# A change to a kernel

A Trainium2 kernel in Tile. Each change is traced through the code before it is run; then its result is given, and at the end why.

## The reference

~~~python
import math
import jax, jax.numpy as jnp
from jax import lax
import numpy as np
D_MODEL = 1024
BATCH = 1
SEQ = 1024
DEPTH = 2
N_A_LAYERS = DEPTH // 2
N_B_LAYERS = DEPTH - N_A_LAYERS
GLA_HEADS = 4
GLA_DK = D_MODEL // 2
GLA_DV = D_MODEL
GLA_HK = GLA_DK // GLA_HEADS
GLA_HV = GLA_DV // GLA_HEADS
GLA_GATE_RANK = 16
GLA_GATE_NORM = 16.0
GLA_CHUNK = 64
DIFF_HEADS = 8
DIFF_HD = D_MODEL // (2 * DIFF_HEADS)
DIFF_VD = 2 * DIFF_HD
DIFF_QK = DIFF_HEADS * 2 * DIFF_HD
DIFF_V = DIFF_HEADS * DIFF_VD
Q_BLOCK = 128
ROPE_THETA = 10000.0
D_FF = 2816
CONV_WIDTH = 3
EPS = 1e-6
kernel_name = 'yoco_gla_diffattn_convffn'
def rmsnorm(x, w):
    xf = x.astype(jnp.float32)
    y = xf * lax.rsqrt(jnp.mean(xf * xf, axis=-1, keepdims=True) + EPS)
    return (y * w.astype(jnp.float32)).astype(x.dtype)
def rope_tables(seq):
    pos = jnp.arange(seq, dtype=jnp.float32)
    inv = ROPE_THETA ** (-jnp.arange(0, DIFF_HD, 2, dtype=jnp.float32) / DIFF_HD)
    f = pos[:, None] * inv[None, :]
    emb = jnp.concatenate([f, f], axis=-1)
    return jnp.cos(emb), jnp.sin(emb)
def apply_rope(x, cos, sin):
    c = cos[None, :, None, None, :]
    s = sin[None, :, None, None, :]
    x1, x2 = jnp.split(x, 2, axis=-1)
    rot = jnp.concatenate([-x2, x1], axis=-1)
    return (x.astype(jnp.float32) * c + rot.astype(jnp.float32) * s).astype(x.dtype)
def gla_mix(h, w_qkvg, w_gk1, w_gk2, b_gk, onorm_w, w_o):
    B, S, _ = h.shape
    C = GLA_CHUNK
    N = S // C
    proj = h @ w_qkvg
    q, k, v, g = jnp.split(proj, [GLA_DK, 2 * GLA_DK, 2 * GLA_DK + GLA_DV], axis=-1)
    gk = jax.nn.log_sigmoid(((h @ w_gk1) @ w_gk2 + b_gk).astype(jnp.float32)) / GLA_GATE_NORM
    def heads_k(t):
        return t.astype(jnp.float32).reshape(B, N, C, GLA_HEADS, GLA_HK).transpose(0, 3, 1, 2, 4)
    q = heads_k(q) * (GLA_HK ** -0.5)
    k = heads_k(k)
    gk = heads_k(gk)
    v = v.astype(jnp.float32).reshape(B, N, C, GLA_HEADS, GLA_HV).transpose(0, 3, 1, 2, 4)
    b = jnp.cumsum(gk, axis=3)
    b_last = b[:, :, :, -1:, :]
    q_in = q * jnp.exp(b)
    k_in = k * jnp.exp(-b)
    k_end = k * jnp.exp(b_last - b)
    causal = jnp.tril(jnp.ones((C, C), dtype=bool))
    scores = jnp.einsum('bhncd,bhnjd->bhncj', q_in, k_in)
    scores = jnp.where(causal, scores, 0.0)
    o_intra = jnp.einsum('bhncj,bhnje->bhnce', scores, v)
    contrib = jnp.einsum('bhncd,bhnce->bhnde', k_end, v)
    decay = jnp.exp(b_last[:, :, :, 0, :])
    def step(state, inp):
        d, c = inp
        return d[..., None] * state + c, state
    init = jnp.zeros((B, GLA_HEADS, GLA_HK, GLA_HV), jnp.float32)
    _, s_prev = lax.scan(step, init, (jnp.moveaxis(decay, 2, 0), jnp.moveaxis(contrib, 2, 0)))
    s_prev = jnp.moveaxis(s_prev, 0, 2)
    o_inter = jnp.einsum('bhncd,bhnde->bhnce', q_in, s_prev)
    o = (o_intra + o_inter).transpose(0, 2, 3, 1, 4).reshape(B, S, GLA_HEADS, GLA_HV)
    o = rmsnorm(o.astype(h.dtype), onorm_w).reshape(B, S, GLA_DV)
    o = o * jax.nn.silu(g)
    return o @ w_o
def shared_kv(h, kv_norm_w, w_kv, cos, sin):
    B, S, _ = h.shape
    kv = rmsnorm(h, kv_norm_w) @ w_kv
    k, v = jnp.split(kv, [DIFF_QK], axis=-1)
    k = apply_rope(k.reshape(B, S, DIFF_HEADS, 2, DIFF_HD), cos, sin)
    v = v.reshape(B, S, DIFF_HEADS, DIFF_VD)
    return k, v
def diff_attn(h, k_sh, v_sh, w_q, lam_p, subln_w, w_o, lam_init, cos, sin):
    B, S, _ = h.shape
    q = apply_rope((h @ w_q).reshape(B, S, DIFF_HEADS, 2, DIFF_HD), cos, sin)
    lp = lam_p.astype(jnp.float32)
    lam = jnp.exp(jnp.sum(lp[0] * lp[1])) - jnp.exp(jnp.sum(lp[2] * lp[3])) + lam_init
    nqb = S // Q_BLOCK
    qb = jnp.moveaxis(q.reshape(B, nqb, Q_BLOCK, DIFF_HEADS, 2, DIFF_HD), 1, 0)
    kpos = jnp.arange(S)
    scale = DIFF_HD ** -0.5
    def block(args):
        qblk, i = args
        s = jnp.einsum('bqhcd,bkhcd->bhcqk', qblk, k_sh).astype(jnp.float32) * scale
        qpos = i * Q_BLOCK + jnp.arange(Q_BLOCK)
        mask = kpos[None, :] <= qpos[:, None]
        s = jnp.where(mask[None, None, None], s, -jnp.inf)
        p = jax.nn.softmax(s, axis=-1)
        a = p[:, :, 0] - lam * p[:, :, 1]
        return jnp.einsum('bhqk,bkhe->bqhe', a.astype(v_sh.dtype), v_sh)
    o = lax.map(block, (qb, jnp.arange(nqb)))
    o = jnp.moveaxis(o, 0, 1).reshape(B, S, DIFF_HEADS, DIFF_VD)
    o = rmsnorm(o, subln_w) * (1.0 - lam_init)
    return o.reshape(B, S, DIFF_V) @ w_o
def conv_ffn(h, w_in, conv_w, conv_b, w_out):
    S = h.shape[1]
    u = h @ w_in
    up = jnp.pad(u, ((0, 0), (CONV_WIDTH - 1, 0), (0, 0)))
    c = sum(up[:, j:j + S, :] * conv_w[j] for j in range(CONV_WIDTH)) + conv_b
    a, g = jnp.split(c, 2, axis=-1)
    return (jax.nn.silu(g) * a) @ w_out
def setup_inputs(seed: int = 0) -> dict:
    key = jax.random.key(seed)
    ks = jax.random.split(key, 24)
    def nrm(k, shape, scale):
        return jax.random.normal(k, shape, jnp.float32) * scale
    def gain(k, shape):
        return 1.0 + 0.02 * jax.random.normal(k, shape, jnp.float32)
    D = D_MODEL
    return {
        'x': nrm(ks[0], (BATCH, SEQ, D), 1.0),
        'attn_norm_w': gain(ks[1], (DEPTH, D)),
        'ffn_norm_w': gain(ks[2], (DEPTH, D)),
        'gla_w_qkvg': nrm(ks[3], (N_A_LAYERS, D, 2 * GLA_DK + 2 * GLA_DV), D ** -0.5),
        'gla_w_gk1': nrm(ks[4], (N_A_LAYERS, D, GLA_GATE_RANK), D ** -0.5),
        'gla_w_gk2': nrm(ks[5], (N_A_LAYERS, GLA_GATE_RANK, GLA_DK), GLA_GATE_RANK ** -0.5),
        'gla_b_gk': nrm(ks[6], (N_A_LAYERS, GLA_DK), 0.1),
        'gla_onorm_w': gain(ks[7], (N_A_LAYERS, GLA_HV)),
        'gla_w_o': nrm(ks[8], (N_A_LAYERS, GLA_DV, D), GLA_DV ** -0.5),
        'kv_norm_w': gain(ks[9], (D,)),
        'w_kv': nrm(ks[10], (D, DIFF_QK + DIFF_V), D ** -0.5),
        'diff_w_q': nrm(ks[11], (N_B_LAYERS, D, DIFF_QK), D ** -0.5),
        'diff_lambda': nrm(ks[12], (N_B_LAYERS, 4, DIFF_HD), 0.1),
        'diff_subln_w': gain(ks[13], (N_B_LAYERS, DIFF_VD)),
        'diff_w_o': nrm(ks[14], (N_B_LAYERS, DIFF_V, D), DIFF_V ** -0.5),
        'ffn_w_in': nrm(ks[15], (DEPTH, D, 2 * D_FF), D ** -0.5),
        'ffn_conv_w': nrm(ks[16], (DEPTH, CONV_WIDTH, 2 * D_FF), CONV_WIDTH ** -0.5),
        'ffn_conv_b': nrm(ks[17], (DEPTH, 2 * D_FF), 0.02),
        'ffn_w_out': nrm(ks[18], (DEPTH, D_FF, D), D_FF ** -0.5),
        'final_norm_w': gain(ks[19], (D,)),
    }
def reference(x, attn_norm_w, ffn_norm_w, gla_w_qkvg, gla_w_gk1, gla_w_gk2, gla_b_gk, gla_onorm_w, gla_w_o,
              kv_norm_w, w_kv, diff_w_q, diff_lambda, diff_subln_w, diff_w_o,
              ffn_w_in, ffn_conv_w, ffn_conv_b, ffn_w_out, final_norm_w):
    S = x.shape[1]
    cos, sin = rope_tables(S)
    h = x
    k_sh = None
    v_sh = None
    for l in range(DEPTH):
        if l == N_A_LAYERS:
            k_sh, v_sh = shared_kv(h, kv_norm_w, w_kv, cos, sin)
        a_in = rmsnorm(h, attn_norm_w[l])
        if l < N_A_LAYERS:
            h = h + gla_mix(a_in, gla_w_qkvg[l], gla_w_gk1[l], gla_w_gk2[l], gla_b_gk[l], gla_onorm_w[l], gla_w_o[l])
        else:
            j = l - N_A_LAYERS
            lam_init = 0.8 - 0.6 * math.exp(-0.3 * l)
            h = h + diff_attn(a_in, k_sh, v_sh, diff_w_q[j], diff_lambda[j], diff_subln_w[j], diff_w_o[j], lam_init, cos, sin)
        h = h + conv_ffn(rmsnorm(h, ffn_norm_w[l]), ffn_w_in[l], ffn_conv_w[l], ffn_conv_b[l], ffn_w_out[l])
    return rmsnorm(h, final_norm_w)
_drawn_inputs = setup_inputs
def setup_inputs(seed=0):
    import zlib
    import numpy as np
    out = dict(_drawn_inputs(seed))
    spreads = {}
    factors = {'ffn_norm_w': 2.716,
     'gla_onorm_w': 3.798,
     'kv_norm_w': 3.954,
     'diff_subln_w': 5.78,
     'final_norm_w': 2.83}
    for name, (base, spread) in spreads.items():
        noise = np.random.default_rng([zlib.crc32(name.encode()), seed]).standard_normal(out[name].shape)
        drawn = base * np.exp(spread * noise) if base else spread * noise
        out[name] = __import__('jax').numpy.asarray(drawn.astype(out[name].dtype))
    for name, factor in factors.items():
        out[name] = (out[name] * factor).astype(out[name].dtype)
    return out
~~~

## The kernel

This version passes the check below. Parts that the changes do not touch are left out, as marked.

~~~python
import math
from collections import deque
from contextlib import ExitStack
import concourse.bass as bass
import concourse.tile as tile
from concourse import mybir
from concourse._compat import with_exitstack
F32 = mybir.dt.float32
F32R = mybir.dt.float32r
BF16 = mybir.dt.bfloat16
AF = mybir.ActivationFunctionType
ALU = mybir.AluOpType
AX = mybir.AxisListType
P = 128
S = 1024
D = 1024
ND = D // P
NB = S // P
HALF = 512
EPS = 1e-6
GH, GK, GV, GR = 4, 128, 256, 16
AH, HD, VD = 8, 64, 128
DFF = 2816
NF = DFF // P
NSLOT = 44
T256 = 7
WIN = 4
LASTF = 3
VGP = 4
OGP = 4
LAM_INIT = 0.8 - 0.6 * math.exp(-0.3 * 1)
NEG = -3.0e38
# ... lines 33 to 59 left out
):
    nc = tc.nc
    PE, ACT, DVE, POOL = nc.tensor, nc.scalar, nc.vector, nc.gpsimd
    const = ctx.enter_context(tc.tile_pool(name="const", bufs=1))
    up = ctx.enter_context(tc.tile_pool(name="up", bufs=NSLOT))
    sm = ctx.enter_context(tc.tile_pool(name="sm", bufs=3))
    pp = ctx.enter_context(tc.tile_pool(name="pp", bufs=8, space=bass.MemoryType.PSUM))
    dram = ctx.enter_context(tc.tile_pool(name="dram", bufs=1, space=bass.MemoryType.DRAM))
    count = [0]
    def uid(s):
        count[0] += 1
        return f"{s}_{count[0]}"
    def U(name, dt=F32):
        return up.tile([P, 1026], dt, tag="u", name=uid(name))[:, 0:1024]
    def rawtile(name):
        return up.tile([P, 1024], F32, tag="raw", name=uid(name), bufs=4)
    def PS(name):
        return pp.tile([P, 512], F32, tag="p", name=uid(name))
    def H(hf):
        return slice(hf * HALF, (hf + 1) * HALF)
    def tt(eng, o, a, b, op):
        eng.tensor_tensor(out=o, in0=a, in1=b, op=op)
    def stt(eng, o, a, s, b, op0, op1):
        eng.scalar_tensor_tensor(out=o, in0=a, scalar=s, in1=b, op0=op0, op1=op1)
    def lo_of(eng, lo, x, hi, scale=1.0):
        stt(eng, lo, x, scale, hi.bitcast(F32), ALU.mult, ALU.subtract)
    ctx.enter_context(tc.manual_schedule(engines={PE.engine, ACT.engine, nc.sync.engine}))
    ACT.preload_act_table_set("natural_log_exp_and_others")
    gains_sb = const.tile([P, 6, ND], F32, name="gains_sb")
    nc.sync.dma_start(gains_sb, gains.rearrange("p (g d) -> p g d", g=6))
    ones = const.tile([P, P], F32, name="ones")
    POOL.memset(ones, 1.0)
    nhalf = const.tile([P, NB], F32, name="nhalf")
    POOL.memset(nhalf, -0.5)
    def gain(g, d):
        return gains_sb[:, g, d:d + 1]
# ... lines 96 to 103 left out
    def plan_ffn(l):
        for i in range(NF):
            plan.append((w_in[l, i], w_in[l, NF + i], "pair"))
    plan_ffn(0)
    def plan_v(c):
        for j in range(4):
            plan.append((w_v[c * 4 + j], (G_KV, 2 * j, 2)))
# ... lines 111 to 120 left out
    LOADS, AHEAD, WENG = 3, 2, DVE
    def emit_load():
        src, *g = plan[nxt[0]]
        nxt[0] += 1
        raw = rawtile("raw")
        nc.sync.dma_start(raw, src)
        if g[-1] == "pair":
            raw = raw, rawtile("raw")
            nc.sync.dma_start(raw[1], g[0])
        loaded.append((raw, g[-1]))
# ... lines 131 to 156 left out
    def halves(x, name, eng=None):
        t = U(name, F32R)
        ACT.activation(t[:, H(0)], x, AF.Copy)
        if eng is POOL:
            tt(POOL, t[:, H(1)], x, t[:, H(0)].bitcast(F32), ALU.subtract)
        else:
            lo_of(DVE, t[:, H(1)], x, t[:, H(0)])
        return t
# ... lines 165 to 183 left out
    def emit_piece():
        ready.append(next(pair[0]))
    def prefetch(n, eng=None):
        while len(ready) < n and (pair or loaded or nxt[0] < len(plan)):
            emit_split(eng)
        while nxt[0] < len(plan) and (not loaded if plan[nxt[0]][-1] == "pair" else
                                      len(loaded) + len(ready) < max(n, LOADS)):
            emit_load()
    def take():
        prefetch(1)
        r = ready.popleft()
        prefetch(AHEAD)
        return r
    def proj_half(w, X, hf, ps=None, ks=range(ND)):
        wh, wl = (t.rearrange("p (k n) -> p k n", k=ND) for t in w)
        o = PS("pf") if ps is None else ps
        for k in ks:
            xh, xl = X[k]
            PE.matmul(o, wh[:, k], xh[:, H(hf)], start=(k == 0), stop=False)
            PE.matmul(o, wl[:, k], xh[:, H(hf)], start=False, stop=False)
            PE.matmul(o, wh[:, k], xl[:, H(hf)], start=False, stop=(k == ND - 1))
        return o
    def proj_F(w, X):
        return [proj_half(w, X, hf) for hf in range(2)]
    def rsqrt_small(y, ssq_ps, n, width, eps=None):
        m = sm.tile([P, NB], F32, tag="rs_m", name=uid("rs_m"))[:, 0:width]
        t = sm.tile([P, NB], F32, tag="rs_t", name=uid("rs_t"))[:, 0:width]
        y0 = sm.tile([P, NB], F32, tag="rs_y", name=uid("rs_y"))[:, 0:width]
# ... lines 212 to 220 left out
    def bcast_rows(col8, hf):
        ps = PS("rb")
        for b in range(4):
            c = col8[:, 4 * hf + b:4 * hf + b + 1]
            PE.matmul(ps[:, b * P:(b + 1) * P], c.broadcast_to([P, P]), ident, start=True, stop=True)
        return ps
    def split(x, scale=1.0, eng=DVE):
        xh = U("xh", F32R)
        xl = U("xl", F32R)
        ACT.activation(xh, x, AF.Copy, scale=scale)
        if eng is POOL:
            tt(POOL, xl, x, xh.bitcast(F32), ALU.subtract)
        else:
            lo_of(DVE, xl, x, xh, scale)
        return xh, xl
    class Norm:
        pool_adds = ND - 1
        def __init__(self, g=None, want_split=True):
            self.X, self.n, self.g, self.want = [], 0, g, want_split
        def add(self, x):
            d = self.n
            self.n += 1
            if self.want:
                self.X.append(split(x, scale=1.0 if self.g is None else gain(self.g, d)))
            if d == 0:
                self.acc = U("ssq")
                ACT.activation(self.acc, x, AF.Square)
            else:
                sq = U("sq")
                ACT.activation(sq, x, AF.Square)
                tt(POOL if d < self.pool_adds else DVE, self.acc, self.acc, sq, ALU.add)
        def finish1(self):
            st = PS("st")
            for b in range(NB):
                PE.matmul(st[:, b:b + 1], self.acc[:, b * P:(b + 1) * P], ones[:, 0:1], start=True, stop=True)
            self.rtok = sm.tile([P, NB], F32, tag="rtok", name=uid("rtok"), bufs=2)
            rsqrt_small(self.rtok, st[:, 0:NB], D, NB)
        def finish2(self):
            self.rbc = U("rbc")
            for hf in range(2):
                DVE.tensor_copy(self.rbc[:, H(hf)], bcast_rows(self.rtok, hf))
    class Wide(Norm):
        pool_adds = ND // 2
        def __init__(self, g, hs):
            super().__init__(g, False)
            self.hs, self.xs, self.f = hs, [], {q: [] for q in ("11", "21", "22", "t1", "t2", "t3", "t4")}
# ... lines 267 to 290 left out
    class Late:
        def __init__(self, g=None):
            self.g, self.X, self.begun = g, [None] * ND, set()
            self.acc = U("ssq")
            self.rtok = sm.tile([P, NB], F32, tag="rtok", name=uid("rtok"), bufs=2)
            self.rbc = U("rbc")
# ... lines 297 to 313 left out
        def finish1(self, hf):
            st = PS("st")
            for b in range(4):
                c = hf * HALF + b * P
                PE.matmul(st[:, b:b + 1], self.acc[:, c:c + P], ones[:, 0:1], start=True, stop=True)
            rsqrt_small(self.rtok[:, 4 * hf:4 * hf + 4], st[:, 0:4], D, 4)
        def finish2(self, hf):
            DVE.tensor_copy(self.rbc[:, H(hf)], bcast_rows(self.rtok, hf))
            if self.g is None:
                return
            for d in range(ND):
                o = self.X[d][:, H(hf)]
                tt(POOL if d % 3 == 2 else DVE, o, o, self.rbc[:, H(hf)], ALU.mult)
                nc.sync.dma_start(out[d][:, H(hf)], o)
    hs = [[dram.tile([P, S], F32, name=f"hs{l}_{d}") for d in range(ND)] for l in range(2)]
    td = [[dram.tile([P, 7, 2, HALF], F32, name=f"td{l}_{j}") for j in range((NF // 2 + 1) // 2)] for l in range(2)]
# ... lines 330 to 336 left out
    X = nm.X
    tps = proj_F(take(), X)
    ident = const.tile([P, P], F32, name="ident")
# ... lines 340 to 345 left out
    bgk_sb = const.tile([P, GH], F32, name="bgk_sb")
# ... lines 347 to 351 left out
    def blocks(t):
        return t.rearrange("p (b t) -> p b t", t=P)
    class Decay:
        def __init__(self, hd):
            self.hd = hd
        def gate(self):
            bias = bgk_sb[:, self.hd:self.hd + 1]
            ab = U("ab")
            self.mn = U("mn")
            for hf in range(2):
                gp = PS("gp")
                PE.matmul(gp, g2h[:, self.hd * P:(self.hd + 1) * P], T[:, H(hf)], start=True, stop=True)
                ACT.activation(ab[:, H(hf)], gp, AF.Abs, bias=bias)
                DVE.tensor_scalar(out=self.mn[:, H(hf)], in0=gp, scalar1=bias, scalar2=0.0, op0=ALU.add, op1=ALU.min)
            ACT.activation(ab, ab, AF.Exp, scale=-1.0)
            ACT.activation(ab, ab, AF.Ln, bias=1.0)
            tt(POOL, self.mn, self.mn, ab, ALU.subtract)
        def scan(self):
            b = self.b = U("b")
            for n in range(NB):
                tk = slice(n * P, (n + 1) * P)
                DVE.tensor_tensor_scan(out=b[:, tk], data0=ones, data1=self.mn[:, tk], initial=0.0,
                                       op0=ALU.mult, op1=ALU.add)
            self.dm = U("dm")
            tt(POOL, blocks(self.dm), blocks(b), blocks(b)[:, :, 63:64].broadcast_to([P, NB, P]), ALU.subtract)
        def exps(self):
            self.ep = U("ep")
            ACT.activation(self.ep, self.dm, AF.Exp, scale=inv)
            ACT.activation(self.dm, self.dm, AF.Exp, scale=-inv)
            ACT.activation(self.b, self.b, AF.Exp, scale=inv)
            self.dec = sm.tile([P, NB], F32, tag="dec", name=uid("dec"), bufs=2)
            DVE.tensor_copy(self.dec, blocks(self.b)[:, :, P - 1])
    class Head:
        def __init__(self, hd):
            self.hd = hd
            self.V = [U("v"), U("v")]
            self.W = [U("wg"), U("wg")]
            self.og, self.a, self.ssq = {}, {}, {}
            self.st = None
        def q(self, hf):
            if hf == 0:
                self.w = take()
                self.qps = []
            self.qps.append(proj_half(self.w, X, hf))
        def q_out(self):
            self.qr = U("qr")
            for hf in range(2):
                tt(DVE, self.qr[:, H(hf)], self.qps[hf], nm.rbc[:, H(hf)], ALU.mult)
        def k(self, hf):
            if hf == 0:
                self.w = take()
                self.kps = []
            else:
                prefetch(VGP)
            self.kps.append(proj_half(self.w, X, hf))
        def k_out(self):
            self.km = U("kr")
            for hf in range(2):
                tt(DVE, self.km[:, H(hf)], self.kps[hf], nm.rbc[:, H(hf)], ALU.mult)
            del self.kps, self.qps, self.w
        def decayed(self, dk):
            self.dec = dk.dec
            tt(DVE, self.km, self.km, dk.dm, ALU.mult)
            self.qm = U("qm")
            stt(DVE, self.qm, self.qr, qscale, dk.ep, ALU.mult, ALU.mult)
            self.ke = U("ke")
            tt(POOL, blocks(self.ke), blocks(self.km), blocks(dk.ep)[:, :, P - 1:P].broadcast_to([P, NB, P]), ALU.mult)
            stt(DVE, self.qr, self.qr, qscale, dk.b, ALU.mult, ALU.mult)
            self.qi = self.qr
        def vg(self, n):
# ... lines 422 to 439 left out
            sg = sm.tile([P, GV], F32, tag="t256", name=uid("sg"), bufs=T256)
# ... lines 441 to 445 left out
        def scores(self, n):
# ... lines 447 to 451 left out
            sc = sm.tile([P, P], F32, tag="t128", name=uid("sc"), bufs=5)
# ... lines 453 to 456 left out
            if n < NB - 1:
                ket = sm.tile([P, P], F32, tag="t128", name=uid("ket"), bufs=5)
                DVE.tensor_copy(ket, wk[:, P:2 * P])
            self.a[n] = sc, ket, wk
        def outputs(self, n):
# ... lines 462 to 473 left out
            if n < NB - 1:
                s = sm.tile([P, GV], F32, tag="t256", name=uid("state"), bufs=T256)
                if n == 0:
                    DVE.tensor_copy(s, wk[:, 2 * P:4 * P])
                else:
                    stt(DVE, s, self.st, self.dec[:, n:n + 1], wk[:, 2 * P:4 * P], ALU.mult, ALU.add)
                self.st = s
            if i == 0:
                self.ssq[j] = sm.tile([P, NB], F32, tag="ossq", name=uid("ossq"), bufs=2)
            junk = sm.tile([P, GV], F32, tag="t256", name=uid("junk"), bufs=T256)
            ACT.activation(junk, o, AF.Square, accum_out=self.ssq[j][:, i:i + 1])
            w = self.W[j][:, i * GV:(i + 1) * GV]
            tt(DVE, w, o, w, ALU.mult)
        def norm(self, j):
            ro = sm.tile([P, NB], F32, tag="ro", name=uid("ro"), bufs=2)
            rsqrt_small(ro[:, 0:4], self.ssq[j][:, 0:4], GV, 4)
            for i in range(4):
                w = self.W[j][:, i * GV:(i + 1) * GV]
                ACT.activation(w, w, AF.Copy, scale=ro[:, i:i + 1])
        def turn(self, j):
            og = self.og[j] = U("og")
            for e in range(2):
                tp = PS("tp")
                for i in range(4):
                    PE.transpose(tp[:, i * P:(i + 1) * P], self.W[j][:, i * GV + e * P:i * GV + (e + 1) * P], ident)
                DVE.tensor_copy(og[:, H(e)], tp)
    od = [dram.tile([P, 2, S], F32, name=f"od{i}") for i in range(GH - 1)]
    def spill(hd, head, j):
        if hd < GH - 1:
            nc.sync.dma_start(od[hd][:, :, H(j)], head.og.pop(j).rearrange("p (e t) -> p e t", e=2))
    decs = [Decay(hd) for hd in range(GH)]
    hds = [None] * GH
    def begin(hd):
        hds[hd] = Head(hd)
    side = {}
    def after(hd, u, f, *a):
        side.setdefault(12 * hd + u, []).append((f, a))
    def gate_rank():
        tf = U("tf")
        for hf in range(2):
            tt(DVE, tf[:, H(hf)], tps[hf], nm.rbc[:, H(hf)], ALU.mult)
        ACT.activation(T, tf, AF.Copy)
        lo_of(DVE, T[32:64], tf[32:64], T[32:64])
    T = U("T", F32R)
    after(0, 1, nm.finish1)
    after(0, 3, nm.finish2)
    after(0, 3, gate_rank)
    for f, u in ((lambda: hds[0].q_out(), 3), (lambda: hds[0].k_out(), 3), (decs[0].gate, 4), (decs[0].scan, 5),
                 (decs[0].exps, 6), (lambda: hds[0].decayed(decs[0]), 6)):
        after(0, u, f)
    for hd in range(GH):
        lag = 3 if hd == 0 else 0
        def call(name, *a, hd=hd):
            getattr(hds[hd], name)(*a)
        if hd > 0:
            after(hd, 1, call, "q_out")
            after(hd, 3, call, "k_out")
            after(hd, 3, lambda hd=hd: hds[hd].decayed(decs[hd]))
        for n in range(NB):
            after(hd, 5 + n + lag, call, "scores", n)
            after(hd, 6 + n + lag, call, "outputs", n)
        for j in range(2):
            after(hd, 9 + 4 * j + lag, call, "norm", j)
            after(hd, 11 + 4 * j + lag, call, "turn", j)
            after(hd, 11 + 4 * j + lag, lambda hd=hd, j=j: spill(hd, hds[hd], j))
        if hd < GH - 1:
            after(hd, 9, decs[hd + 1].gate)
            after(hd, 10, decs[hd + 1].scan)
            after(hd, 11, decs[hd + 1].exps)
    O = []
    def og_load(k):
        t = rawtile("ogr")
        nc.sync.dma_start(t, od[k // 2][:, k % 2])
        O.append(split(t))
    for k in range(OGP):
        after(GH - 1, 12 - OGP + k, og_load, k)
    def run_side(u):
        for f, a in side.pop(u, ()):
            f(*a)
    for hd in range(GH):
        begin(hd)
        for u in range(12):
            if u < 2:
                hds[hd].q(u)
            elif u < 4:
                hds[hd].k(u - 2)
            else:
                hds[hd].vg(u - 4)
            run_side(12 * hd + u)
    del X
    nf = Wide(G_FFN0, hs[0])
    wos = [take() for _ in range(2)]
    pss = [[PS("wo"), PS("wo")] for _ in range(2)]
    for k in range(ND - 2):
        for d in range(2):
            for hf in range(2):
                proj_half(wos[d], O, hf, pss[d][hf], [k])
        run_side(12 * GH + k)
        if k + OGP < ND - 2:
            og_load(k + OGP)
    prev = hds[GH - 1]
    for e in range(2):
        oh, ol = U("oh", F32R), U("ol", F32R)
        for j in range(2):
            src = prev.og[j][:, H(e)]
            ACT.activation(oh[:, H(j)], src, AF.Copy)
            lo_of(DVE, ol[:, H(j)], src, oh[:, H(j)])
        O.append((oh, ol))
    for d in range(ND):
        t = U("h")
        nc.sync.dma_start(t, xT[d])
        if d >= 2:
            wos.append(take())
            pss.append([None, None])
        for hf in range(2):
            ps = proj_half(wos[d], O, hf, pss[d][hf], range(ND - 2 if d < 2 else 0, ND))
            tt(DVE, t[:, H(hf)], ps, t[:, H(hf)], ALU.add)
        wos[d] = None
        nf.add(t)
    del O, wos, pss, t
    cv = const.tile([P, 2, 2 * NF, 4], F32, name="cv")
    nc.sync.dma_start(cv, conv.rearrange("p (l f c) -> p l f c", l=2, c=4))
    def ffn(l, nm, g):
        nonlocal AHEAD
        nonlocal LOADS
        F = nm.f
        FS = ("11", "t2", "21", "t3", "t1", "t4", "22")
        up_tiles = {}
        def mid(i, n, o):
            ua, ug = up_tiles[i]
            a1, a2, g1, g2 = (t[:, 2 + q * HALF:2 + (q + 1) * HALF] for t in (ua, ug) for q in range(2))
            if n == 0:
                ACT.activation(a1, o, AF.Copy)
            elif n == 1:
                tt(DVE, a2, o, a1, ALU.add)
                if i == 0:
                    POOL.tensor_copy(a1, g2)
            elif n == 2:
                tt(DVE, g2 if i == 0 else a1, o, a1, ALU.add)
            elif n == 3:
                tt(DVE, g1, o, a2, ALU.add)
            elif n == 4:
                tt(DVE, g2, o, g1, ALU.add)
                tt(DVE, a2, o, a2, ALU.add)
            elif n == 5:
                tt(DVE, g1, o, g1, ALU.add)
                tt(POOL, ug[:, 2:2 + S], ug[:, 2:2 + S], nm.rbc, ALU.mult)
            else:
                tt(DVE, a2, o, a2, ALU.add)
                tt(POOL, ua[:, 2:2 + S], ua[:, 2:2 + S], nm.rbc, ALU.mult)
        def product(i, n):
            if n == 0:
                ut = [up.tile([P, 1026], F32, tag="u", name=uid("u")) for _ in range(2)]
                for t in ut:
                    POOL.memset(t[:, 0:2], 0.0)
                up_tiles[i] = ut
            w = take()
            o = PS("pf")
            fs = F[FS[n]]
            for k in range(ND // 2):
                wh, wl = w[:, k * P:(k + 1) * P], w[:, HALF + k * P:HALF + (k + 1) * P]
                xh, xl = fs[k][:, H(0)], fs[k][:, H(1)]
                PE.matmul(o, wh, xh, start=(k == 0), stop=False)
                PE.matmul(o, wl, xh, start=False, stop=False)
                PE.matmul(o, wh, xl, start=False, stop=(k == ND // 2 - 1))
            return o
        def conv_0(f, ut):
            c = U("c")
            ACT.activation(c, ut[:, 2:2 + S], AF.Identity, scale=cv[:, l, f, 2:3], bias=cv[:, l, f, 3:4])
            return c
        def conv_1(f, ut, c):
            stt(DVE, c, ut[:, 1:1 + S], cv[:, l, f, 1:2], c, ALU.mult, ALU.add)
            stt(DVE, c, ut[:, 0:S], cv[:, l, f, 0:1], c, ALU.mult, ALU.add)
        ca, cg = {}, {}
        def conv_a(i):
            ca[i] = conv_0(i, up_tiles[i][0])
            conv_1(i, up_tiles[i][0], ca[i])
            up_tiles[i][0] = None
        def conv_g0(i):
            cg[i] = conv_0(NF + i, up_tiles[i][1])
            conv_1(NF + i, up_tiles.pop(i)[1], cg[i])
        def conv_g1(i):
            gt = cg.pop(i)
            ACT.activation(gt, gt, AF.Silu)
            a = ca.pop(i)
            tt(DVE, a, a, gt, ALU.mult)
            ca["m" if i % 2 == 0 else "a"] = a
            if i % 2 == 1:
                mix(i)
        spills = []
        def spill_m():
            for dst, src in spills:
                nc.sync.dma_start(dst, src.rearrange("p (n t) -> p n t", n=2) if len(dst.shape) == 3 else src)
            spills.clear()
        def mix(i):
            m, a = ca.pop("m"), ca.pop("a")
            b11, b12, b21, b22 = m[:, H(0)], m[:, H(1)], a[:, H(0)], a[:, H(1)]
            q, e = divmod(i // 2, 2)
            dst = td[l][q][:, :, e]
            t, u = U("mt"), U("mt")
            tt(POOL, t[:, H(0)], b12, b11, ALU.subtract)
            tt(POOL, t[:, H(1)], b22, t[:, H(0)], ALU.subtract)
            tt(POOL, b12, b22, b12, ALU.subtract)
            tt(POOL, u[:, H(0)], b21, t[:, H(1)], ALU.subtract)
            spills.extend([(dst[:, 2:4], a), (dst[:, 0:2], m), (dst[:, 4:6], t), (dst[:, 6], u[:, H(0)])])
        NJ = NF // 2
        CG = (0, 1, 2, 4, 6)
        SRC = (0, 1, 5, 4, 3, 6, 2)
        E, O, lp, rp, rraw, acc, ht = {}, {}, {}, {}, {}, {}, []
        t1, t2 = {}, {}
        def load_w(f):
            t = (O if f % 2 else E)[f // 2] = U("wo")
            nc.sync.dma_start(t, w_out[l, f])
        def load_r(n, j):
            if n < 7:
                r = rraw[n, j] = rawtile("tr")
                k = min(2, NJ - j)
                nc.sync.dma_start(r[:, 0:k * HALF].rearrange("p (e t) -> p e t", e=k), td[l][j // 2][:, SRC[n], 0:k])
        def factors(n, j):
            a, b = ((w[j][:, H(0)], w[j][:, H(1)]) if j in w else (None, None) for w in (E, O))
            if n == 0:
                x = a[0]
            elif n == 1:
                x = U("ws")[:, H(0)]
                tt(POOL, x, a[0], a[1], ALU.subtract)
            elif n == 2:
                x = a[0]
                tt(POOL, a[1], a[1], b[1], ALU.add)
                tt(DVE, x, a[1], x, ALU.subtract)
            elif n == 3:
                x = a[1]
            elif n == 4:
                x = a[0]
                tt(POOL, x, b[0], x, ALU.subtract)
                del E[j]
            elif n == 5:
                x = b[1]
            else:
                x = b[0]
                del O[j]
            lp[n, j] = halves(x, "lp")
            rp[n, j] = halves(rraw[n, j - j % 2][:, H(j % 2)], "rp")
            if j % 2 == 1 or j == NJ - 1:
                del rraw[n, j - j % 2]
        def unit(n, j, d):
            if (n, d) not in acc:
                acc[n, d] = PS("out")
            o, w, x = acc[n, d], lp[n, j], rp[n, j]
            wh, wl = w[:, d * P:(d + 1) * P], w[:, HALF + d * P:HALF + (d + 1) * P]
            PE.matmul(o, wh, x[:, H(0)], start=(j == 0), stop=False)
            PE.matmul(o, wl, x[:, H(0)], start=False, stop=False)
            PE.matmul(o, wh, x[:, H(1)], start=False, stop=(j == NJ - 1))
        def gather(n, d):
            o = acc.pop((n, d))
            if n < 2:
                t = (t1, t2)[n]
                if d % 2 == 0:
                    t[d // 2] = U("pt")
                ACT.activation(t[d // 2][:, H(d % 2)], o, AF.Copy)
                return
            h11, h12, h21, h22 = (ht[k][:, H(q)] for k in (d, d + 4) for q in range(2))
            if n == 2:
                p1, p7 = t1[d // 2][:, H(d % 2)], t2[d // 2][:, H(d % 2)]
                tt(POOL, h11, h11, p1, ALU.add)
                tt(DVE, p1, o, p1, ALU.add)
                tt(DVE, p7, p1, p7, ALU.add)
                tt(POOL, h12, h12, p1, ALU.add)
                tt(POOL, h21, h21, p7, ALU.add)
                tt(DVE, h22, h22, p7, ALU.add)
                if d % 2 == 1:
                    del t1[d // 2], t2[d // 2]
            elif n == 3:
                tt(DVE, h12, o, h12, ALU.add)
                tt(DVE, h22, o, h22, ALU.add)
            elif n == 4:
                tt(DVE, h12, o, h12, ALU.add)
            elif n == 5:
                tt(DVE, h21, o, h21, ALU.add)
            else:
                tt(DVE, h11, o, h11, ALU.add)
                sink.add(d, 0, ht[d])
        AHEAD = WIN
        for i in range(NF):
            for p, n in enumerate(range(7) if i else (0, 2, 1, 3, 4, 5, 6)):
                if i == NF - 1:
                    AHEAD, LOADS = min(WIN, 6 - p), 0
                    if p > 0:
                        load_w(2 * p - 2)
                    if p in (3, 5):
                        load_r(0, p - 3)
                    if p > 4:
                        factors(0, p - 5)
                mid(i, n, product(i, n))
                if i == NF - 1:
                    del F[FS[n]]
                if i == 0 and n == 1:
                    nm.finish1()
                if i == 0 and n == 4:
                    nm.finish2()
                if i > 0 and n == 2:
                    conv_a(i - 1)
                if i > 0 and n == 3:
                    conv_g0(i - 1)
                    if i < NF - 1:
                        conv_g1(i - 1)
                if n == 4:
                    spill_m()
        steps = [(n, j) for n in range(7) for j in range(NJ)]
        for g_, (n, j) in enumerate(steps):
            if g_ == CG[0]:
                conv_g1(NF - 2)
            if g_ == CG[1]:
                conv_a(NF - 1)
            if g_ == CG[2]:
                conv_g0(NF - 1)
            if g_ == CG[3]:
                conv_g1(NF - 1)
            if g_ == CG[4]:
                spill_m()
            if 0 <= g_ + 6 < NJ:
                load_w(2 * (g_ + 6))
            if 8 <= g_ < 8 + NJ:
                load_w(2 * (g_ - 8) + 1)
            if 19 <= g_ < 19 + ND:
                t = U("h")
                nc.sync.dma_start(t, hs[l][g_ - 19])
                ht.append(t)
            if g_ + 4 < len(steps) and steps[g_ + 4][1] % 2 == 0:
                load_r(*steps[g_ + 4])
            if g_ + 2 < len(steps):
                factors(*steps[g_ + 2])
            if n == 4 and j == NJ - 1:
                sink = Late(g)
            if n == 6:
                AHEAD, LOADS = 2, 3
                if j > 5:
                    prefetch(min(4, j - 5))
                if j >= NJ - LASTF:
                    continue
            for d in range(4):
                unit(n, j, d)
            del lp[n, j], rp[n, j]
            if j == NJ - 1:
                for d in range(4):
                    gather(n, d)
            if n == 5 and j < ND:
                sink.add(j, 1, ht[j])
            if n == 5 and j == ND:
                sink.finish1(1)
            if n == 5 and j == ND + 2:
                sink.finish2(1)
            if n == 6 and j < 4:
                sink.add(j + 4, 0, ht[j + 4])
        for d in range(4):
            for j in range(NJ - LASTF, NJ):
                unit(6, j, d)
            gather(6, d)
        lp.clear()
        rp.clear()
        return sink
    nkv = ffn(0, nf, None)
    first[0] = True
    AHEAD = 2
    lp = U("lp")[:, 0:4 * HD].rearrange("p (a d) -> p a d", a=4)
    nc.sync.dma_start(lp, lam_p.rearrange("p (a d) -> p a d", a=4))
    sub_sb = const.tile([P, 1], F32, name="sub_sb")
    nc.sync.dma_start(sub_sb, subln)
    maskb = const.tile([P, P], BF16, name="maskb")
    identb = const.tile([P, P], BF16, name="identb")
    DVE.tensor_copy(identb, ident)
    mraw = U("mraw")[:, 0:P]
    nc.sync.dma_start(mraw, maskb_t)
    DVE.tensor_copy(maskb, mraw)
    X = nkv.X
    ls = sm.tile([P, 2], F32, tag="ls", name="ls", bufs=1)
    lj = U("lj")[:, 0:2 * HD].rearrange("p (a d) -> p a d", a=2)
    for j in range(2):
        tt(DVE, lj[:, j], lp[:, 2 * j], lp[:, 2 * j + 1], ALU.mult)
    DVE.tensor_reduce(out=ls, in_=lj, axis=AX.X, op=ALU.add)
    le = sm.tile([P, 2], F32, tag="le", name="le", bufs=1)
    ACT.activation(le, ls, AF.Exp)
    nlam = const.tile([P, 1], F32, name="nlam")
    tt(DVE, nlam, le[:, 1:2], le[:, 0:1], ALU.subtract)
    DVE.tensor_scalar(out=nlam, in0=nlam, scalar1=-LAM_INIT, scalar2=None, op0=ALU.add)
    sub_w = const.tile([P, 1], F32, name="sub_w")
    DVE.tensor_scalar(out=sub_w, in0=sub_sb, scalar1=1.0 - LAM_INIT, scalar2=None, op0=ALU.mult)
    vd = [dram.tile([NB, P, 512], F32, name=f"vd{c}") for c in range(2)]
    kd = [dram.tile([P, S], F32, name=f"kd{i}") for i in range(AH)]
    qd = [dram.tile([P, S], F32, name=f"qd{i}") for i in range(AH)]
    def v_block(c, n, ws):
        vp = PS("vp")
        tk = slice(n * P, (n + 1) * P)
        for k in range(ND):
            xh, xl = X[k]
            wh = ws[k // 2][0][:, H(k % 2)]
            wl = ws[k // 2][1][:, H(k % 2)]
            PE.matmul(vp, xh[:, tk], wh, start=(k == 0), stop=False)
            PE.matmul(vp, xh[:, tk], wl, start=False, stop=False)
            PE.matmul(vp, xl[:, tk], wh, start=False, stop=(k == ND - 1))
        return vp
    def v_out(c, n, vp):
        vt = U("vt")[:, 0:512]
        ACT.activation(vt, vp, AF.Copy, scale=nkv.rtok[:, n:n + 1])
        nc.sync.dma_start(vd[c][n], vt)
    vws = {}
    def v_unit(c, k, n):
        if k == 0:
            vws[c] = [take() for _ in range(4)]
        vp = v_block(c, n, vws[c])
        if k == NB - 1:
            del vws[c]
        return vp
    pend = []
    for c in range(2):
        for k, n in enumerate((4, 5, 6, 7, 0, 1, 2, 3)):
# ... lines 889 to 904 left out
    def rope_end():
        while tails:
            dst, y, xw = tails.popleft()
            tt(POOL, xw, xw, sinr, ALU.mult)
            tt(POOL, y, y, xw, ALU.add)
            nc.sync.dma_start(dst, y)
# ... lines 911 to 929 left out
    def kq_units(hh):
        return [(rope_unit, dst, sc, hf, part) for dst, sc in ((kd[hh], 1.0), (qd[hh], HD ** -0.5))
                for hf in range(2) for part in range(2)]
    class Attn:
        def __init__(self, hh):
            self.KS, self.q, self.qb = [], [], {}
            self.p, self.ah, self.al, self.sp, self.sq = {}, {}, {}, {}, {}
            self.hh, self.raw, self.vraw = hh, deque(), deque()
# ... lines 938 to 952 left out
        def k_stack(self):
            r = self.raw.popleft()
            hi = U("sh", F32R)
            ACT.activation(hi, r, AF.Copy)
            tt(POOL, hi[HD:P], r[HD:P], hi[HD:P].bitcast(F32), ALU.subtract)
            self.KS.append(hi)
        def v_split(self):
            self.vh, self.vl = split(self.vraw.popleft(), eng=POOL)
        def q_split(self, i):
            qs = slice(i * P, (i + 1) * P)
            qh = sm.tile([P, 2 * P], F32R, tag="t256", name=uid("qh"), bufs=T256)
            ql = sm.tile([P, 2 * P], F32R, tag="t256", name=uid("ql"), bufs=T256)
            for c in range(2):
                o = slice(c * P, (c + 1) * P)
                ACT.activation(qh[:, o], self.q[c][:, qs], AF.Copy)
                tt(POOL, ql[:, o], self.q[c][:, qs], qh[:, o].bitcast(F32), ALU.subtract)
            self.qb[i] = qh, ql
        def begin(self):
            self.osb = U("osb")
            self.ss = sm.tile([P, NB], F32, tag="ss", name=uid("ss"), bufs=2)
            self.s2 = sm.tile([P, NB], F32, tag="s2", name=uid("s2"), bufs=2)
        def scores(self, i):
            L = (i + 1) * P
# ... lines 976 to 990 left out
        def weights(self, i):
            L = (i + 1) * P
            sps = self.sp.pop(i)
            mx = sm.tile([P, 2, 2], F32, tag="mx", name=uid("mx"))
            sums = sm.tile([P, 2, 2], F32, tag="sums", name=uid("sums"))
# ... lines 996 to 1010 left out
        def combine(self, i):
            L = (i + 1) * P
            es, sums = self.p[i]
            if L > HALF:
                tt(DVE, sums[:, :, 0], sums[:, :, 0], sums[:, :, 1], ALU.add)
            rc = sm.tile([P, 2], F32, tag="rc", name=uid("rc"))
            DVE.reciprocal(rc[:, 0:1], sums[:, 1, 0:1])
            stt(DVE, rc[:, 1:2], sums[:, 0, 0:1], nlam, rc[:, 0:1], ALU.mult, ALU.mult)
            stt(DVE, es[0][:, 0:L], es[1][:, 0:L], rc[:, 1:2], es[0][:, 0:L], ALU.mult, ALU.add)
            stt(DVE, self.s2[:, i:i + 1], sums[:, 0, 0:1], EPS, sums[:, 0, 0:1], ALU.mult, ALU.mult)
# ... lines 1021 to 1041 left out
        def values(self, p):
# ... lines 1043 to 1051 left out
            sq = sm.tile([P, 256], F32, tag="t256", name=uid("osq"), bufs=T256)
# ... lines 1053 to 1055 left out
        def squares(self, p):
            st = PS("sv")
            sq = self.sq.pop(p)
            for j in range(2):
                PE.matmul(st[:, j:j + 1], sq[:, j * P:(j + 1) * P], ones[:, 0:1], start=True, stop=True)
            DVE.tensor_copy(self.ss[:, 2 * p:2 * p + 2], st[:, 0:2])
        def norm(self):
            self.ro = sm.tile([P, NB], F32, tag="ro", name=uid("ro"), bufs=2)
            rsqrt_small(self.ro, self.ss, VD, NB, self.s2)
        def finish(self):
            for hf in range(2):
                stt(DVE, self.osb[:, H(hf)], self.osb[:, H(hf)], sub_w, bcast_rows(self.ro, hf), ALU.mult, ALU.mult)
    osp = [dram.tile([P, S], F32, name=f"osp{i}") for i in range(AH - 2)]
    h, on, wdo = [], [], {}
    n1 = Wide(G_FFN1, hs[1])
    def residual(d):
        t = U("h")
        tt(DVE, t, X[d][0].bitcast(F32), X[d][1].bitcast(F32), ALU.add)
        X[d] = None
        h.append(t)
    osr = deque()
    def o_load(q):
        t = U("osr")
        nc.sync.dma_start(t, osp[q])
        osr.append(t)
    def o_split():
        on.append(split(osr.popleft()))
# ... lines 1083 to 1109 left out
    AHEAD, LOADS = 1, 2
# ... lines 1111 to 1118 left out
    WENG = DVE
    fill = {s: [] for s in range(-2, steps)}
    def spread(units, s0, s1):
        n = s1 - s0 + 1
        for s in range(n):
            fill[s0 + s] += units[len(units) * s // n:len(units) * (s + 1) // n]
# ... lines 1125 to 1131 left out
    for s in range(-2, steps + 5):
# ... lines 1133 to 1185 left out
        if s == steps - 1:
            AHEAD, LOADS, WENG = 2, 3, DVE
# ... lines 1188 to 1201 left out
def _layout(inputs):
# ... lines 1203 to 1207 left out
    def pd(v):
        return v.reshape(-1, P).T
    a["gains"] = c(np.concatenate([pd(f["attn_norm_w"][0]), pd(f["ffn_norm_w"][0]), pd(f["ffn_norm_w"][1]),
                                   pd(f["kv_norm_w"]), pd(f["attn_norm_w"][1]), pd(f["final_norm_w"])], axis=1))
    def kt(w, k0=0, nk=ND):
        return w.reshape(ND, P, -1)[k0:k0 + nk].transpose(1, 0, 2).reshape(P, -1)
# ... lines 1214 to 1234 left out
    def cols(w):
        return c(np.stack([kt(w[:, i * P:(i + 1) * P]) for i in range(w.shape[1] // P)]))
    a["w_go"] = cols(f["gla_w_o"][0])
    a["w_in"] = c(np.stack([cols(f["ffn_w_in"][l]) for l in range(2)]))
    cw = np.concatenate([f["ffn_conv_w"], f["ffn_conv_b"][:, None]], axis=1)
    a["conv"] = c(cw.reshape(2, 4, 2 * NF, P).transpose(3, 0, 2, 1).reshape(P, -1))
    a["w_out"] = c(f["ffn_w_out"].reshape(2, NF, P, D))
    wkv = f["w_kv"]
    a["w_v"] = c(np.stack([kt(wkv[:, 1024 + g * 512:1024 + (g + 1) * 512], 2 * j, 2) for g in range(2) for j in range(4)]))
    def rope_cols(w):
        return cols(w.reshape(D, AH, 2, 2, HD // 2).transpose(0, 1, 3, 2, 4).reshape(D, D))
# ... lines 1246 to 1259 left out
_INS = ["xT", "gains", "gk1", "gk2", "bgk", "onorm", "w_gla", "w_go", "w_in", "conv", "w_out", "w_v", "w_k", "w_q",
        "lam_p", "subln", "w_do", "cos_t", "sin_t", "ident_t", "maskb_t"]
def kernel(**inputs):
# ... lines 1263 to 1268 left out
    for name in _INS:
        arrays[f"in_{name}"] = a[name]
        args.append(nc.dram_tensor(f"in_{name}", a[name].shape, mybir.dt.from_np(a[name].dtype),
                                   kind="ExternalInput").ap())
    args.append(nc.dram_tensor("out_0", (ND, P, S), F32, kind="ExternalOutput").ap())
# ... lines 1274 to 1279 left out
~~~

## The check

Each version is built for the chip and then run in the instruction-level simulator with its race detector on. The run must end, and the outputs must be finite and agree with the reference within bounds. A version can fail by a data race, a semaphore race, a deadlock, NaN or inf, wrong values, a read of memory that it has not written, or a refusal by the build. The simulator fills memory that was never written with NaN and refuses most reads of bytes that still belong to an earlier tile. Tile gives a tile its slot at its first write; tiles of one tag take their slots in the order in which the code first writes them, while other ready work may be reordered; a deadlock over slots is found when the kernel is built. The race detector takes semaphore waits and drains, with what follows from them, as order. Queue order serves between TensorE's matmuls and transposes, except in the row-tile case below; on another engine it does not order a compute instruction's write after an earlier compute instruction's read, whatever the distance. It also counts as data races, when nothing orders them, two engines on one PSUM bank and 32-partition quadrant, reads included; two matmuls from different row tiles of one tiling mode into one bank and quadrant; and two Pool instructions in which different Q7 cores both read or both write the same 16 partitions, the cores being counted from each operand's start partition. A wait on an engine's compute instruction covers its earlier compute instructions. Most reads of SBUF or PSUM bytes last written under another tensor's name are refused, padding included.

## Change 1, to the kernel above

~~~diff
--- before.py
+++ after.py
@@ -675,6 +675,8 @@
             tt(POOL, t[:, H(1)], b22, t[:, H(0)], ALU.subtract)
             tt(POOL, b12, b22, b12, ALU.subtract)
             tt(POOL, u[:, H(0)], b21, t[:, H(1)], ALU.subtract)
+            if i == NF - 1:
+                rraw[0, i // 2] = m
             spills.extend([(dst[:, 2:4], a), (dst[:, 0:2], m), (dst[:, 4:6], t), (dst[:, 6], u[:, H(0)])])
         NJ = NF // 2
         CG = (0, 1, 2, 4, 6)
@@ -685,7 +687,7 @@
             t = (O if f % 2 else E)[f // 2] = U("wo")
             nc.sync.dma_start(t, w_out[l, f])
         def load_r(n, j):
-            if n < 7:
+            if (n, j) != (0, NJ - 1):
                 r = rraw[n, j] = rawtile("tr")
                 k = min(2, NJ - j)
                 nc.sync.dma_start(r[:, 0:k * HALF].rearrange("p (e t) -> p e t", e=k), td[l][j // 2][:, SRC[n], 0:k])
~~~

### Trace

1. The diff, hunk by hunk.
 - Hunk 1, in `mix(i)`: for `i == NF - 1` (21), `rraw[0, 10] = m`. This keeps an SBUF tile of tag "u" under a new key and emits no instruction.
 - Hunk 2, in `load_r`: `if n < 7` becomes `if (n, j) != (0, NJ - 1)`, NJ = 11. The load for (0, 10) disappears, with one "raw" tile and one DMA from `td[l][5]`.

2. Which calls reach `load_r`? From the last projection come (0, 0) and (0, 2), at p = 3 and 5. From the step loop comes `steps[g_ + 4]` with even j. `steps` has n in `range(7)`, so `n < 7` was always true and `SRC[n]` stays in range. Only (0, 10), index 10, issued at g_ = 6, is dropped, once per `ffn` call.

3. Does `rraw[0, 10]` exist before its reader? `conv_g1(NF - 1)` runs at g_ = CG[3] = 4. It pops `ca[21]`, stores it as "a" since 21 is odd, and calls `mix(21)`. "m" was stored at g_ = 0 by `conv_g1(20)`. The reader is `factors(0, 10)`, called when g_ + 2 = 10, so g_ = 8. Nothing deletes the key earlier: `del rraw[n, j - j % 2]` fires for (0, 10) only inside that call. The dictionary is created in `ffn` before the projection loop. The key is present.

4. Are the values the same? The dropped load took `td[l][5][:, SRC[0], 0:1]` with SRC[0] = 0 and k = 1 into columns 0:512. `mix(21)` has divmod(10, 2) = (5, 0), and `(dst[:, 0:2], m)` writes `m[:, 0:512]` at index 0. The reader takes `rraw[0, 10][:, H(0)]`, thus `m[:, 0:512]`, which is b11. Is b11 overwritten between? `mix` writes t, u and `b12`; b12 is `m[:, H(1)]`, columns 512:1024, disjoint. The FP32 bytes are those the round trip would have returned.

5. Who wrote those bytes, and under which name? `conv_0(20, ...)` writes all 1024 columns of the U tile, `conv_1` updates it in place, and `tt(DVE, a, a, gt, ALU.mult)` finishes it. The reader holds that same tile, so no bytes of another name are read.

6. Are the new accesses legal and ordered? `halves(x, "rp")` issues an ACT Copy of `m[:, H(0)]` and a DVE `lo_of` on it. Both are SBUF FP32, 128 partitions from partition 0, so the two DVE inputs share a start quadrant. The ACT read follows the DVE multiply as a read-after-write on a tracked tile, for which Tile generates the wait. The Pool write to b12 and the spill DMA's read touch no byte that these reads conflict with.

7. Can the longer hold on `m` exhaust tag "u"? Before, its last traced reader was the spill DMA at g_ = 6; now it is `halves` in `factors(0, 10)` at g_ = 8. During `factors(0, 10)` the printed code holds E[0..10] = 11, O[0] = 1, three lp/rp pairs = 6, and `m` = 1: 19, with perhaps `nm.acc` and `nm.rbc`. Later, before E is deleted at n = 4, it holds E 11, O 11, ht 8, t1/t2 4 and lp/rp 6: 40 plus the same outer tiles. These fit in 44 in the passing code. The outer tiles do not shrink between the two points, so g_ = 8 lies about twenty below a level that already builds. No slot cycle arises there.

8. Does dropping the raw tile disturb its tag? Four slots serve one allocation fewer; each remaining tile of `load_r` is still written by its own DMA and last read in `factors`. For (n, 10) with n ≥ 1 the loads remain. The earliest, (1, 10), is issued at g_ = 17, after the spill at g_ = 6 that writes `td[l][5]`.

9. Can in-order ACT hang? ACT at g_ = 8 needs the DVE product whose Silu stands on ACT at g_ = 0, earlier in its order. That product depends on no later ACT or sync instruction. The wait points backwards.

10. Does the second `ffn` differ? `rraw`, `spills` and `ca` are created anew per call and `td[1]` is separate, so the same trace holds.

11. Weighing: no fault remains. The riskiest new access is the ACT read of `m[:, H(0)]` in `factors(0, 10)`. It is closed by `tt(POOL, b12, b22, b12, ALU.subtract)` touching only H(1), and by the tracked dependency on the DVE multiply. The forecast is a pass.

Verdict before the run: it passes the check (chance of passing: 95 in 100).

### Result

The version passed the check.

## Why change 1 passed

A near version produced NaN or inf:

~~~text
NonfiniteError: td0_5_99 has 65536 nan elements, 100%
~~~

From that version to this one:

~~~diff
--- before.py
+++ after.py
@@ -676,7 +676,9 @@
             tt(POOL, b12, b22, b12, ALU.subtract)
             tt(POOL, u[:, H(0)], b21, t[:, H(1)], ALU.subtract)
+            if i == NF - 1:
+                rraw[0, i // 2] = m
             spills.extend([(dst[:, 2:4], a), (dst[:, 0:2], m), (dst[:, 4:6], t), (dst[:, 6], u[:, H(0)])])
         NJ = NF // 2
-        CG = (0, 1, 3, 4, 7)
+        CG = (0, 1, 2, 4, 6)
         SRC = (0, 1, 5, 4, 3, 6, 2)
         E, O, lp, rp, rraw, acc, ht = {}, {}, {}, {}, {}, {}, []
@@ -686,5 +688,5 @@
             nc.sync.dma_start(t, w_out[l, f])
         def load_r(n, j):
-            if n < 7:
+            if (n, j) != (0, NJ - 1):
                 r = rraw[n, j] = rawtile("tr")
                 k = min(2, NJ - j)
~~~

In the starting kernel, one place that is easy to break is the load of step (0, 10) from `td[l][5]`. It is issued at `g_ = 6` by `load_r(*steps[g_ + 4])`, while the data reach that tensor only through `spill_m()`, run when `g_ == CG[4]`. With CG[4] = 6 the spill is traced earlier in the same trip, so the load follows it.

The near version kept the load but had `CG = (0, 1, 3, 4, 7)`, so the load at trip 6 precedes the first write of `td[0][5]` at trip 7. The message fits: `td0_5` is l = 0, index 5, and 65536 is 128 × 512, the one block that k = 1 reads.

Here `(n, j) != (0, NJ - 1)` removes that load, `rraw[0, i // 2] = m` hands over the SBUF tile holding the same columns, and the spill is back at 6. The next reader, (1, 10), loads at `g_ = 17`. Of `m`, `mix` writes only `m[:, H(1)]`, so b11 stays intact.

The deciding rule rests on the check, whose simulator fills memory that was never written with NaN: in Tile, the bytes of a DRAM tile must be written before their first read in traced order. The message shows the unwritten DRAM read as NaN.

On a chip. No chip run of this version is shown, and a pass in the simulator leaves that open.

The trace in hindsight. The forecast was right. Steps 3, 4 and 8 decided it: the key is set at `g_ = 4` and read at `g_ = 8`, columns 0:512 of `m` equal what the dropped load fetched, and (1, 10) loads at `g_ = 17`, after the spill at 6. Recounted, step 7 gives 11 + 1 + 6 + 1 = 19 at `g_ = 8` and 11 + 11 + 8 + 4 + 6 = 40 later. Its "with perhaps `nm.acc` and `nm.rbc`" was left open; the passing build settles that the slots suffice.

To carry over. When a DRAM round trip is replaced by handing over the SBUF tile, check that the tile still holds the exact columns the load fetched, that it is kept until its reader, and that every remaining load of that tensor is traced after the spill.
